# A change to a kernel

A Trainium2 kernel in Tile. Each change is traced through the code before it is run; then its result is given, and at the end why.

## The inputs

From the reference program:

~~~python
D_MODEL = 1024
BATCH = 1
SEQ = 256
DEPTH = 1
MEM_LEN = 256
CHUNK = 64
ML_HEADS = 4
ML_DV = D_MODEL // ML_HEADS
ML_DQK = ML_DV // 2
ML_QK_W = ML_HEADS * ML_DQK
ML_V_W = ML_HEADS * ML_DV
GDN_DK = 128
GDN_DV = 128
GDN_QK_HEADS = D_MODEL // GDN_DK
GDN_V_HEADS = 2 * GDN_QK_HEADS
GDN_QK_W = GDN_QK_HEADS * GDN_DK
GDN_V_W = GDN_V_HEADS * GDN_DV
GDN_CONV_CH = 2 * GDN_QK_W + GDN_V_W
CONV_K = 4
XA_HEADS = 4
XA_DH = D_MODEL // XA_HEADS
N_EXPERTS = 32
TOP_K = 4
D_EXPERT = D_MODEL
SWIGLU_LIMIT = 7.0
SWIGLU_ALPHA = 1.702
MOE_BLOCK = 256
DN_ALPHA = (2 * DEPTH) ** 0.25
DN_BETA = (8 * DEPTH) ** -0.25
LN_EPS = 1e-5
RMS_EPS = 1e-6
IN_SPLITS = (ML_QK_W, ML_QK_W, ML_V_W, ML_V_W, 2 * ML_HEADS,
             GDN_CONV_CH, GDN_V_W, GDN_V_HEADS, GDN_V_HEADS, D_MODEL, D_MODEL)
IN_W = sum(IN_SPLITS)
kernel_name = 'hybrid_mlstm_gdn_xattn_moe_deepnorm'
~~~

The reference program's inputs, by name, type and shape:

~~~text
x: float32 [1, 256, 1024]
mem: float32 [1, 256, 1024]
ln_in_g: float32 [1024]
ln_in_b: float32 [1024]
w_in: float32 [1, 1024, 11304]
ml_gate_bias: float32 [1, 8]
ml_norm_g: float32 [1, 1024]
gdn_conv_w: float32 [1, 4, 4096]
gdn_a_log: float32 [1, 16]
gdn_dt_bias: float32 [1, 16]
gdn_norm_g: float32 [1, 128]
w_branch_ml: float32 [1, 1024, 1024]
w_branch_gdn: float32 [1, 2048, 1024]
w_mix_out: float32 [1, 1024, 1024]
ln1_g: float32 [1, 1024]
ln1_b: float32 [1, 1024]
xa_wq: float32 [1, 1024, 1024]
xa_wk: float32 [1, 1024, 1024]
xa_wv: float32 [1, 1024, 1024]
xa_wo: float32 [1, 1024, 1024]
ln2_g: float32 [1, 1024]
ln2_b: float32 [1, 1024]
w_router: float32 [1, 1024, 32]
b_router: float32 [1, 32]
w_gu: float32 [1, 32, 1024, 2048]
b_gu: float32 [1, 32, 2048]
w_dn: float32 [1, 32, 1024, 1024]
b_dn: float32 [1, 32, 1024]
ln3_g: float32 [1, 1024]
ln3_b: float32 [1, 1024]
~~~

## The kernel

This version passes the check below. Parts that the changes do not touch are left out, as marked.

~~~python
from contextlib import ExitStack
import concourse.bass as bass
import concourse.tile as tile
from concourse import mybir
from concourse._compat import with_exitstack
F32 = mybir.dt.float32
F32R = mybir.dt.float32r
BF16 = mybir.dt.bfloat16
I32 = mybir.dt.int32
U32 = mybir.dt.uint32
AF = mybir.ActivationFunctionType
OP = mybir.AluOpType
AX = mybir.AxisListType
PSUM = bass.MemoryType.PSUM
DRAM = bass.MemoryType.DRAM
S = 256
D = 1024
KT = 8
CH = 64
NCH = S // CH
HQ = 8
# ... lines 22 to 53 left out
        self.first, self.last, self.evac, self.before, self.after = first, last, evac, before, after
        self.ps, self.half_evac = None, None
@with_exitstack
def tile_layer(ctx: ExitStack, tc: tile.TileContext, A, out, stop=None):
# ... lines 58 to 67 left out
    sm = ctx.enter_context(tc.tile_pool(name="small", bufs=2))
# ... lines 69 to 75 left out
    mk_pool = lctx.enter_context(tc.tile_pool(name="mix_small", bufs=1))
    def ps_proj(name):
        return psum.tile([128, 512], F32, name=name, tag="pp", bufs=3)
    def ps_misc(name):
        return psum.tile([128, 512], F32, name=name, tag="pt", bufs=5)
    def a1(shape, dt, name):
        return act1.tile(shape, dt, name=name, tag="a1")
    def a2(shape, dt, name):
        return act2.tile(shape, dt, name=name, tag="a2")
# ... lines 85 to 92 left out
    def load(b, by_cols=False):
        b.raw = wpool.tile([128, KT, 256], F32, name="w_raw", tag="w_raw", bufs=2)
        b.hi, b.lo = [], []
        for c in range(2 if by_cols else 0):
            cs = slice(c * 128, (c + 1) * 128)
# ... lines 98 to 103 left out
    def split_part(b, c):
# ... lines 105 to 110 left out
        nc.scalar.copy(hi, raw)
# ... lines 112 to 114 left out
    def half(b, c, ks=None):
        xh, xl = b.x
        if b.ps is None:
            if b.last and not b.half_evac:
                b.ps = ps_proj("ps_proj").rearrange("p (c t) -> p c t", c=2)
            else:
                b.ps = [ps_proj("ps_proj0")[:, :256], ps_misc("ps_proj1")[:, :256]]
        cs = slice(c * 128, (c + 1) * 128)
        o = b.ps[c] if isinstance(b.ps, list) else b.ps[:, c]
        for k in ks or range(KT):
            st, sp = b.first and k == 0, b.last and k == KT - 1
            if b.tm:
                wh, wl = b.hi[k // 4][:, k % 4], b.lo[k // 4][:, k % 4]
                nc.tensor.matmul(o, xh[:, k, cs], wh, start=st, stop=False, skip_group_check=True)
                nc.tensor.matmul(o, xh[:, k, cs], wl, start=False, stop=False, skip_group_check=True)
                nc.tensor.matmul(o, xl[:, k, cs], wh, start=False, stop=sp, skip_group_check=True)
            else:
                wh, wl = b.hi[c][:, k], b.lo[c][:, k]
                nc.tensor.matmul(o, wh, xh[:, k], start=st, stop=False, skip_group_check=True)
# ... lines 134 to 141 left out
    def drain(g):
        if g in sides:
            for _ in g:
# ... lines 145 to 184 left out
    def evac_now(gen):
        for _ in gen:
            pass
    ident = const.tile([128, 128], F32, name="ident")
    imj = mk_pool.tile([128, 128], F32, name="imj")
# ... lines 190 to 205 left out
    def affine_col(dst, src, g, b, on_act):
        if on_act:
            nc.scalar.activation(dst, src, AF.Identity, bias=b, scale=g)
        else:
            nc.vector.tensor_scalar(dst, src, g, b, op0=OP.mult, op1=OP.add)
    def transpose_split(src, hi, lo, gb=None):
        for kp in range(KT // 2):
            ps = ps_misc("ps_tr").rearrange("p (k t) -> p k t", k=2)
# ... lines 214 to 221 left out
                    c = 2 * kp + k
                    affine_col(h[:, k], ps[:, k], gb[:, c:c + 1], gb[:, 8 + c:9 + c], bool(k))
            nc.scalar.copy(hi[:, 2 * kp:2 * kp + 2], h)
            nc.vector.tensor_sub(lo[:, 2 * kp:2 * kp + 2], h, hi[:, 2 * kp:2 * kp + 2])
            yield
    def gen_affine(gb, g, b, n):
        bcast_row(gb[:, 0], g)
        bcast_row(gb[:, 1], b)
        for _ in range(n):
            yield
        for t in range(2):
            yield
            nc.vector.tensor_mul(hres[:, t], hres[:, t], gb[:, 0])
            yield
            nc.vector.tensor_add(hres[:, t], hres[:, t], gb[:, 1])
    def small_params():
        P = {}
        P["gb_r"] = t2([16, 128], "gb_r")
        for i, nm in enumerate(("ln_in_g", "ln_in_b")):
            nc.gpsimd.dma_start(P["gb_r"][8 * i:8 * i + 8], A[nm].rearrange("(k p) -> k p", p=128))
        rb = P["rb"] = mk_pool.tile([128, 2], F32, name="rb")
        nc.gpsimd.memset(rb, 0.0)
        def col(dst, ap, off, n, step):
            nc.gpsimd.dma_start(dst, bass.AP(tensor=ap.tensor, offset=ap.offset + off, ap=[[step, n], [1, 1]]))
        col(rb[0:4, 0:1], A["ml_gate_bias"], 0, 4, 1)
        col(rb[64:68, 0:1], A["ml_gate_bias"], 4, 4, 1)
        for par in range(2):
            col(rb[96 + 8 * par:104 + 8 * par, 0:1], A["gdn_dt_bias"], par, 8, 2)
            col(rb[96 + 8 * par:104 + 8 * par, 1:2], A["gdn_a_log"], par, 8, 2)
        P["smif"] = mk_pool.tile([128, KT, 8], F32, name="smif")
        P["sgab"] = mk_pool.tile([128, KT, 32], F32, name="sgab")
        nc.gpsimd.dma_start(P["smif"], w_in[:, MIF0:MIF0 + 8].rearrange("(k p) c -> p k c", p=128))
        nc.gpsimd.dma_start(P["sgab"], w_in[:, GA0:GA0 + 32].rearrange("(k p) c -> p k c", p=128))
        P["cw_r"] = t2([128, 128], "cw_r")
        nc.gpsimd.dma_start(P["cw_r"], A["gdn_conv_w"][0].rearrange("j (t c) -> (j t) c", c=128))
        P["ng_r"] = t2([9, 128], "ng_r")
        nc.gpsimd.dma_start(P["ng_r"][0:8], A["ml_norm_g"][0].rearrange("(t c) -> t c", c=128))
        nc.gpsimd.dma_start(P["ng_r"][8:9], A["gdn_norm_g"])
        return P
    P = small_params()
    wsm = a2([128, KT, 128], F32, "wsm")
    wsm_s = a2([128, 2, KT, 128], F32R, "wsm_s")
    wsm_hi, wsm_lo = wsm_s[:, 0], wsm_s[:, 1]
    nc.gpsimd.memset(wsm, 0.0)
    mask128 = mk_pool.tile([128, 128], F32, name="mask128")
    nc.vector.tensor_scalar(mask128, imj, 0.0, NEG, op0=OP.is_lt, op1=OP.mult)
    mask_t = mk_pool.tile([128, CH], F32, name="mask_t")
    mask_n = mk_pool.tile([128, CH], F32, name="mask_n")
    for par in range(2):
        q = slice(par * 64, par * 64 + 64)
# ... lines 272 to 285 stand in the diff
    nc.gpsimd.tensor_copy(wsm[:, :, 0:4], P["smif"][:, :, 0:4])
    nc.gpsimd.tensor_copy(wsm[:, :, 64:68], P["smif"][:, :, 4:8])
    gab = P["sgab"].rearrange("p k (w h two) -> p k w two h", w=2, two=2)
    for par in range(2):
        nc.gpsimd.tensor_copy(wsm[:, :, 96 + 8 * par:104 + 8 * par], gab[:, :, 0, par])
        nc.gpsimd.tensor_copy(wsm[:, :, 32 + 8 * par:40 + 8 * par], gab[:, :, 1, par])
    hT_hi = a1([128, KT, S], F32R, "hT_hi")
    hT_lo = a1([128, KT, S], F32R, "hT_lo")
    memT_hi = a1([128, KT, S], F32R, "memT_hi")
    memT_lo = a1([128, KT, S], F32R, "memT_lo")
    kT_sp = a1([128, KT, S], F32, "kT_sp")
    kT_d = dram.tile([128, KT * S], F32, name="kT_d")
    memT_d = dram.tile([2, 128, KT * S], F32R, name="memT_d")
    C = {}
    def gen_ln_in():
        st = sm.tile([128, 2, 2, 6], F32, name="ln_st0")
        mv = sm.tile([128, 2, 4], F32, name="ln_mv0")
        for _ in range(LY0):
            yield
        for t in range(2):
            for i in range(2):
                nc.vector.bn_stats(st[:, t, i], hres[:, t, i * 512:(i + 1) * 512])
            nc.vector.bn_aggr(mv[:, t, 0:2], st[:, t])
        nc.scalar.activation(mv[:, :, 2], mv[:, :, 1], AF.Sqrt, bias=eps_ln)
        nc.vector.reciprocal(mv[:, :, 3], mv[:, :, 2])
        for _ in range(LY1):
            yield
        for t in range(2):
            nc.vector.tensor_scalar(hres[:, t], hres[:, t], mv[:, t, 0:1], mv[:, t, 3:4], op0=OP.subtract, op1=OP.mult)
        pg = ps_misc("ps_gbin")
        nc.tensor.transpose(pg[:, :16], P["gb_r"], ident[:16, :16])
        gbc = mk_pool.tile([128, 16], F32, name="gbc_in")
        nc.vector.tensor_copy(gbc, pg[:, :16])
        for _ in range(LY):
            yield
        for i, _ in enumerate(transpose_split(hres, hT_hi, hT_lo, gbc)):
            if i % LK == LK - 1:
                yield
    def ev_xk(u):
        def f(ps):
            nc.scalar.copy(kT_sp[:, 2 * u:2 * u + 2], ps)
            if u == 3:
                for i, m in enumerate((memT_hi, memT_lo)):
                    nc.gpsimd.dma_start(memT_d[i], m.rearrange("p k t -> p (k t)"))
                nc.gpsimd.dma_start(kT_d, kT_sp.rearrange("p k t -> p (k t)"))
            return
            yield
        return f
    def gen_rows0():
        fac = C["fac"] = mk_pool.tile([128, 1], F32, name="fac")
        nc.scalar.activation(fac, P["rb"][:, 1:2], AF.Exp)
        nc.vector.tensor_scalar(fac, fac, -1.0, None, op0=OP.mult)
        nc.scalar.copy(wsm_hi, wsm)
        nc.vector.tensor_sub(wsm_lo, wsm, wsm_hi)
# ... lines 340 to 347 stand in the diff
        nc.tensor.transpose(pv[:, 128:137], P["ng_r"], ident[:9, :9])
        cw = C["cw"] = mk_pool.tile([128, 4, 32], F32, name="cw")
        nc.vector.tensor_copy(cw, pv[:, 0:128].rearrange("p (j t) -> p j t", j=4))
        ng = C["ng"] = mk_pool.tile([128, 9], F32, name="ng")
        nc.vector.tensor_copy(ng, pv[:, 128:137])
        return
        yield
    def gen_rows():
        rb, fac = P["rb"], C["fac"]
        ps = ps_misc("ps_small")
        for k in range(KT):
            nc.tensor.matmul(ps[:, :S], wsm_hi[:, k], hT_hi[:, k], start=k == 0, stop=False)
            nc.tensor.matmul(ps[:, :S], wsm_hi[:, k], hT_lo[:, k], start=False, stop=False)
            nc.tensor.matmul(ps[:, :S], wsm_lo[:, k], hT_hi[:, k], start=False, stop=k == KT - 1)
        stack = C["stack"] = mk_pool.tile([96, S], F32, name="stack")
        nc.vector.memset(stack, 0.0)
        L = slice(64, 112)
        R = a2([128, 8, S], F32, "row_tmp")
        rows, sp_u, sp_w, sp_l, cum, dmul = (R[:, i] for i in range(6))
        li = R[0:MH, 6]
        bcum = R[0:MH, 7]
        nc.vector.tensor_scalar(rows[L], ps[L, :S], rb[L, 0:1], sgn[L], op0=OP.add, op1=OP.mult)
        nc.vector.tensor_scalar(li, ps[0:4, :S], rb[0:4, 0:1], None, op0=OP.add)
        nc.scalar.activation(sp_w[L], rows[L], AF.Abs)
        nc.scalar.activation(sp_u[L], sp_w[L], AF.Exp, scale=-1.0)
        nc.vector.memset(dmul, 1.0)
        for c in range(NCH):
            nc.vector.memset(dmul[96:128, c * CH:c * CH + 1], 0.0)
        nc.vector.tensor_scalar(sp_w[L], sp_u[L], 1.0, None, op0=OP.add)
        for _ in range(RY[0]):
            yield
        nc.scalar.activation(sp_l[L], sp_w[L], AF.Ln)
        nc.vector.scalar_tensor_tensor(sp_u[L], sp_w[L], 1.0, sp_u[L], op0=OP.subtract, op1=OP.subtract)
        nc.vector.reciprocal(sp_w[L], sp_w[L])
        for _ in range(RY[1]):
            yield
        nc.scalar.activation(stack[32:48], ps[32:48, :S], AF.Sigmoid)
        nc.vector.tensor_mul(sp_u[L], sp_u[L], sp_w[L])
        nc.vector.tensor_sub(sp_l[L], sp_l[L], sp_u[L])
        nc.vector.scalar_tensor_tensor(rows[L], rows[L], 0.0, sp_l[L], op0=OP.max, op1=OP.add)
        nc.vector.tensor_scalar(rows[L], rows[L], fac[L], None, op0=OP.mult)
        nc.vector.tensor_tensor_scan(cum[L], dmul[L], rows[L], 0.0, op0=OP.mult, op1=OP.add)
# ... lines 390 to 396 stand in the diff
        nc.scalar.copy(bcum, cum[64:68])
        for _ in range(RY[3]):
# ... lines 399 to 413 stand in the diff
        for _ in range(RY[4]):
            yield
        ma = rows[0:MH]
        nc.vector.tensor_sub(ma, li, bcum)
        nc.vector.memset(sp_u[0:MH], 0.0)
        mc = sp_l[0:MH]
        nc.vector.tensor_tensor_scan(mc, sp_u[0:MH], ma, 0.0, op0=OP.add, op1=OP.max)
        mcs = C["mcs"] = mk_pool.tile([32 + MH, S], F32R, name="mcs")
        nc.gpsimd.memset(mcs.bitcast(F32), 0.0)
        nc.scalar.copy(mcs[0:MH], mc)
        mfl = sp_w[0:MH]
        nc.vector.tensor_add(mfl, bcum, mc)
        for _ in range(RY[5]):
            yield
        nc.vector.tensor_sub(mcs[32:32 + MH], mc, mcs[0:MH])
        pe = ps_misc("ps_gtot")
        pe1 = pe[:, :NCH * HV].rearrange("p (c h) -> p c h", c=NCH)
        for c in range(NCH):
            nc.tensor.matmul(pe1[:, c], gam[:, c * CH + CH - 1:c * CH + CH].to_broadcast([16, 128]),
                             r16.rearrange("r p h -> r h p"), start=True, stop=True)
        pc = pe[:, 128:144].rearrange("p (t q h) -> p t q h", t=2, q=2)
        for t in range(2):
            nc.tensor.transpose(pc[:, t, 0], ma[:, t * 128:(t + 1) * 128], ident[:MH, :MH])
            nc.tensor.transpose(pc[:, t, 1], mfl[:, t * 128:(t + 1) * 128], ident[:MH, :MH])
        egt = C["egt"] = mk_pool.tile([128, NCH, HV], F32, name="egt")
        nc.scalar.activation(egt, pe1, AF.Exp)
        mflo = C["mflo"] = mk_pool.tile([128, 2, MH], F32, name="mflo")
        nc.scalar.activation(mflo, pc[:, :, 1], AF.Exp, scale=-1.0)
        mcol = C["mcol"] = mk_pool.tile([128, 2, MH], F32, name="mcol")
        nc.vector.tensor_copy(mcol, pc[:, :, 0])
    def gen_decay():
        gcol, gam = C["gcol"], C["gsp"]
        e_t = C["e_t"] = a2([128, HQ, NCH, CH], F32, "e_t")
        e_n = C["e_n"] = a2([128, HQ, NCH, CH], F32, "e_n")
        et2 = e_t.rearrange("p h c i -> p (h c) i")
        en2 = e_n.rearrange("p h c i -> p (h c) i")
        for hp in range(4):
            pd = ps_misc("ps_dec").rearrange("p (h c i) -> p h c i", h=2, c=NCH)
# ... lines 452 to 463 stand in the diff
            ms = slice(16 * hp, 16 * hp + 16)
            nc.scalar.activation(en2[:, ms], en2[:, ms], AF.Exp)
            nc.scalar.activation(et2[:, ms], et2[:, ms], AF.Exp)
    kq, vP, kdt = [], [], []
    ss = mk_pool.tile([128, NCH, 16], F32, name="ss")
    one_col = mk_pool.tile([128, 63], F32, name="one_col")
    nc.gpsimd.memset(one_col, 0.0)
    nc.gpsimd.memset(one_col[:, 31:32], 1.0)
    ss_sel = mk_pool.tile([64, 8, 2], F32, name="ss_sel")
    nc.gpsimd.memset(ss_sel, 0.0)
    for hh in range(2):
        p = slice(32 * hh, 32 * hh + 8)
        nc.gpsimd.tensor_copy(ss_sel[p, :, hh], ident[p, p])
    b2 = mk_pool.tile([128, NCH, HQ], F32, name="b2")
    begam = mk_pool.tile([128, NCH, HQ], F32, name="begam")
    rbeta = mk_pool.tile([128, NCH, HQ], F32, name="rbeta")
    def conv_taps(ps, ch0):
        cw = C["cw"]
        y = t2([128, 2, S], "cv_y")
        for c in range(2):
            nc.scalar.activation(y[:, c], ps[:, c], AF.Copy, scale=cw[:, 3, ch0 + c:ch0 + c + 1])
        for j in range(1, 4):
            for c in range(2):
                nc.vector.scalar_tensor_tensor(y[:, c, j:], ps[:, c, :S - j], cw[:, 3 - j, ch0 + c:ch0 + c + 1],
                                               y[:, c, j:], op0=OP.mult, op1=OP.add)
        return y
    def ev_k(u, is_q):
        def f(ps):
            if not kq:
                for i in range(2):
                    kq.append(a2([128, 4, NCH, 2, CH], F32, f"kq{i}"))
                    kdt.append(a2([128, 4, NCH, 128], F32, f"kdt{i}"))
            y = conv_taps(ps, 2 * u + (0 if is_q else 8))
            yield
            g, h0 = u // 2, 2 * (u % 2)
            own = kq[g][:, h0:h0 + 2, :, int(is_q)].rearrange("p h c i -> p (h c) i")
            nc.scalar.activation(own, y.rearrange("p h (c i) -> p (h c) i", i=CH), AF.Silu)
            if not is_q:
                dup = a1([128, 8, 2, CH], F32, "kdup")
                nc.gpsimd.tensor_copy(dup, own[:, :, None, :].to_broadcast([128, 8, 2, CH]))
            sq = t2([128, 2, S], "k_sq")
            nc.scalar.activation(sq.rearrange("p h (c i) -> p (h c) i", i=CH), own, AF.Square)
            yield
            yield
            if "ps_ss" not in C:
                C["ps_ss"] = ps_misc("ps_ss")[:64, :S]
            r = u + (0 if is_q else 4)
            for hh in range(2):
                nc.tensor.matmul(C["ps_ss"][32 * hh:32 * hh + 32], one_col[:, 31 - r:63 - r], sq[:, hh],
                                 start=r == 0, stop=r == 7)
            if is_q:
                return
            for hh in range(2):
                if u == 3 and hh:
                    p = ps_misc("ps_ssc")[:, :NCH * 16].rearrange("p (c h) -> p c h", c=NCH)
                    for c in range(NCH):
                        for par in range(2):
                            nc.tensor.matmul(p[par * 64:par * 64 + 64, c], ss_r[:, c * CH:(c + 1) * CH],
                                             ss_sel.rearrange("r a b -> r (a b)"), start=True, stop=True)
                    nc.vector.tensor_copy(ss, p)
                pk = ps_misc("ps_kt").rearrange("p (c d) -> p c d", c=NCH)
# ... lines 525 to 529 left out
                if KD[2 * u + hh]:
                    nc.vector.tensor_mul(kdt[g][:, h0 + hh], pk,
                                         C["edec"][:, :, 2 * u + hh:2 * u + hh + 1].to_broadcast([128, NCH, 128]))
                for c in range(0 if KD[2 * u + hh] else NCH):
                    nc.scalar.activation(kdt[g][:, h0 + hh, c], pk[:, c], AF.Copy,
                                         scale=C["edec"][:, c, 2 * u + hh:2 * u + hh + 1])
                yield
        return f
    def gen_kk():
        e_t, e_n, gcol = C["e_t"], C["e_n"], C["gcol"]
        yield
        t = sm.tile([128, NCH, HQ], F32, name="b2_t")
        nc.vector.tensor_scalar(t, ss[:, :, HQ:], 1e-6, None, op0=OP.add)
        nc.vector.reciprocal(b2, t)
        nc.vector.tensor_mul(b2, b2, gcol[:, :, 1])
        nc.scalar.activation(t, t, AF.Sqrt)
        nc.vector.reciprocal(t, t)
        nc.vector.tensor_mul(rbeta, t, gcol[:, :, 1])
        nc.vector.tensor_mul(begam, b2, C["egam"])
        for hh in range(HQ):
            pk = ps_misc("ps_kk").rearrange("p (c w i) -> p c w i", c=NCH, w=2)
            kv = kq[hh // 4][:, hh % 4]
            for c in range(NCH):
                for par in range(2):
                    nc.tensor.matmul(pk[par * 64:par * 64 + 64, c], kv[:, c, 0], kv[:, c].rearrange("p w i -> p (w i)"),
                                     start=True, stop=True)
            nc.vector.tensor_mul(e_n[:, hh], e_n[:, hh], b2[:, :, hh][:, :, None].to_broadcast([128, NCH, CH]))
            nc.vector.tensor_mul(e_n[:, hh], e_n[:, hh], pk[:, :, 0])
            nc.vector.tensor_mul(e_t[:, hh], e_t[:, hh], pk[:, :, 1])
            yield
    def gen_inv():
        a_n = C["e_n"]
# ... lines 562 to 573 left out
        for _ in range(4):
            yield
        for j in range(31):
            n = 31 - j
            nc.vector.tensor_tensor(t1[:, :n, :j + 1], am[:, j + 1:, j:j + 1].to_broadcast([128, n, j + 1]),
                                    xm[:, j:j + 1, :j + 1].to_broadcast([128, n, j + 1]), op=OP.mult)
# ... lines 580 to 583 left out
        x_t = C["x_t"] = a2([128, HQ * NCH, CH], F32, "x_t")
        for par in range(2):
            nc.gpsimd.memset(x_t[par * 64 + 32:par * 64 + 64, :, 0:32], 0.0)
        xt_d = dram.tile([4, 32, 32, 32], F32, name="xt_d")
        x_d = dram.tile([2, 32, 32, 32], F32, name="x_d")
        nc.gpsimd.dma_start(xt_d.rearrange("q m j i -> (q m) j i"), xmt)
        for par in range(2):
            nc.gpsimd.dma_start(x_d[par], xm[par * 64:par * 64 + 32])
        x_n = [t2([128, 16, 32], "x_n") for _ in range(2)]
        for q in (1, 3, 0, 2):
            b = q % 2
            nc.gpsimd.dma_start(x_t[q * 32:(q + 1) * 32, :, b * 32:b * 32 + 32], xt_d[q].rearrange("m j i -> j m i"))
        for par in range(2):
            for hf in range(2):
                nc.gpsimd.dma_start(x_n[hf][par * 64:par * 64 + 32],
                                    x_d[par, hf * 16:hf * 16 + 16].rearrange("m i j -> i m j"))
        for _ in range(IY):
            yield
        for hf in range(2):
            ms = slice(hf * 16, hf * 16 + 16)
            w_s = t2([128, 16, 32], "w_s")
            pw = ps_misc("ps_w").rearrange("p (m i) -> p m i", i=32)
            for m in range(16):
                mm = hf * 16 + m
                for p0 in (0, 64):
                    nc.tensor.matmul(pw[p0:p0 + 32, m], an2[p0 + 32:p0 + 64, mm, 0:32], x_t[p0 + 32:p0 + 64, mm, 32:64],
                                     start=True, stop=True)
            for p0 in (0, 64):
                nc.vector.tensor_copy(w_s[p0:p0 + 32], pw[p0:p0 + 32])
            yield
            py = ps_misc("ps_y").rearrange("p (m i) -> p m i", i=32)
            for m in range(16):
                for p0 in (0, 64):
                    nc.tensor.matmul(py[p0:p0 + 32, m], x_n[hf][p0:p0 + 32, m], w_s[p0:p0 + 32, m], start=True, stop=True)
            for p0 in (0, 64):
                nc.vector.tensor_scalar(x_t[p0:p0 + 32, ms, 32:64], py[p0:p0 + 32], -1.0, None, op0=OP.mult)
            yield
    def ev_v(u):
        def f(ps):
            if not vP:
                for i in range(2):
                    vP.append(a2([128, 4, NCH, 128], F32, f"vP{i}"))
            y = conv_taps(ps, 16 + 2 * u)
            yield
            vt = t2([128, NCH, 2, CH], "v_t")
            nc.scalar.activation(vt.rearrange("p c a i -> p a c i"), y.rearrange("p a (c i) -> p a c i", i=CH), AF.Silu)
            yield
            yield
            pv = ps_misc("ps_vt").rearrange("p (c d) -> p c d", c=NCH)
            for c in range(NCH):
                nc.tensor.transpose(pv[:, c], vt[:, c].rearrange("p a i -> p (a i)"), ident)
            for c in range(NCH):
                nc.scalar.activation(vP[u // 4][:, u % 4, c], pv[:, c], AF.Copy, scale=rbeta[:, c, u:u + 1])
# ... lines 637 to 642 stand in the diff
        egam, egt = C["egam"], C["egt"]
        st = a2([128, HQ, 2, 128], F32, "state")
        for c in range(NCH):
            V = {}
            def key_state(g):
                gs = slice(4 * g, 4 * g + 4)
                p = ps_misc("ps_ks").rearrange("p (h d) -> p h d", h=4)
                for k in range(4):
                    for par in range(2):
                        nc.tensor.matmul(p[par * 64:par * 64 + 64, k], kq[g][:, k, c, 0], st[:, 4 * g + k, par],
                                         start=True, stop=True)
                t1 = t2([128, 4, 128], "sc_t")
                nc.vector.tensor_mul(t1, p, begam[:, c, gs][:, :, None].to_broadcast([128, 4, 128]))
                nc.vector.tensor_sub(vP[g][:, :, c], vP[g][:, :, c], t1)
            def solve(g):
                gs = slice(4 * g, 4 * g + 4)
                p = ps_misc("ps_vn").rearrange("p (h d) -> p h d", h=4)
# ... lines 660 to 666 stand in the diff
                    p = ps_misc("ps_qs").rearrange("p (h d) -> p h d", h=4)
                    for k in range(4):
                        for par in range(2):
                            nc.tensor.matmul(p[par * 64:par * 64 + 64, k], kq[g][:, k, c, 1], st[:, 4 * g + k, par],
                                             start=True, stop=True)
                    nc.vector.tensor_mul(vP[g][:, :, c], p, egam[:, c, gs][:, :, None].to_broadcast([128, 4, 128]))
            def update(g):
                gs = slice(4 * g, 4 * g + 4)
                if c + 1 < NCH:
                    if c:
                        nc.vector.tensor_mul(st[:, gs], st[:, gs],
                                             egt[:, c, 8 * g:8 * g + 8].rearrange("p (h a) -> p h a", a=2)[:, :, :, None]
                                             .to_broadcast([128, 4, 2, 128]))
# ... lines 680 to 686 stand in the diff
                            nc.vector.tensor_add(st[:, gs, par], st[:, gs, par], pd[par])
                        else:
                            nc.vector.tensor_copy(st[:, gs, par], pd[par])
            def output(g):
                gs = slice(4 * g, 4 * g + 4)
                o = vP[g][:, :, c]
# ... lines 693 to 700 stand in the diff
                    nc.vector.tensor_copy(o, p)
                osq = t2([128, 4, 128], "o_sq")
                nc.scalar.activation(osq, o, AF.Square)
                nc.vector.tensor_reduce(oss[:, c, gs], osq, axis=AX.X, op=OP.add)
            if c:
                key_state(0)
                yield
                key_state(1)
            solve(0)
            yield
            solve(1)
            update(0)
            yield
            update(1)
            output(0)
            yield
            output(1)
        t = sm.tile([128, NCH, HQ], F32, name="os_t")
        nc.vector.tensor_scalar(t, ss[:, :, :HQ], 128e-6, 128e-12, op0=OP.mult, op1=OP.add)
        nc.vector.scalar_tensor_tensor(t, oss, 1.0 / 128.0, t, op0=OP.mult, op1=OP.add)
        nc.scalar.activation(t, t, AF.Sqrt)
        nc.vector.reciprocal(t, t)
        oT = C["oT"] = [a2([128, KT, S], F32, f"oT{g}") for g in range(2)]
        for g in range(2):
            for c in range(NCH):
                o = vP[g][:, :, c]
                nc.vector.tensor_mul(o, o, t[:, c, 4 * g:4 * g + 4][:, :, None].to_broadcast([128, 4, 128]))
                yield
                p = ps_misc("ps_ot").rearrange("p (h a t) -> p h a t", h=4, a=2)
                for k in range(4):
                    nc.tensor.transpose(p[:, k].rearrange("p a t -> p (a t)"), o[:, k], ident)
                nc.scalar.activation(oT[g].rearrange("p (h a) t -> p h a t", a=2)[:, :, :, c * CH:(c + 1) * CH], p,
                                     AF.Copy, scale=C["ng"][:, 8:9])
    M = {}
    def ev_mqk(u):
        def f(ps):
            if "qk" not in M:
                M["qk"] = a1([128, 2, MH, S], F32, "mqk")
            nc.scalar.activation(M["qk"][:, u // 2, 2 * (u % 2):2 * (u % 2) + 2], ps, AF.Copy,
                                 scale=1.0 if u < 2 else 128.0 ** -0.5)
            return
            yield
        return f
    def ev_mv(u):
        def f(ps):
            if "v" not in M:
                M["v"] = a1([128, 2, MH, 256], F32, "mvt")
            nc.scalar.copy(M["v"][:, :, u], ps)
            return
            yield
        return f
    def gen_mlstm():
        mqk, mvt, mc, mcol, mflo = M["qk"], M["v"], C["mcs"], C["mcol"], C["mflo"]
        hm = M["h"] = a1([128, 2, D], F32, "hm")
        v4 = mk_pool.tile([128, 3, MH, 2], F32, name="ml_v")
        E = {}
        def scores(hd):
            pa = ps_misc("ps_crow")
            nc.tensor.matmul(pa[:, :S], sel_m[:, hd], mc, start=True, stop=True)
            pb = ps_misc("ps_ms")
# ... lines 761 to 763 left out
            nc.vector.tensor_scalar(e[:, 0:256], pa[:, 0:256], -1.0, mcol[:, 0, hd:hd + 1], op0=OP.mult, op1=OP.add)
            nc.vector.tensor_scalar(e[:, 256:384], pa[:, 128:256], -1.0, mcol[:, 1, hd:hd + 1], op0=OP.mult, op1=OP.add)
            ed = e.rearrange("p (a b) -> p a b", a=3)[:, 0::2]
            nc.vector.tensor_add(ed, ed, mask128[:, None, :].to_broadcast([128, 2, 128]))
# ... lines 768 to 770 left out
        def values(hd):
            e = E[hd]
            pn = ps_misc("ps_mn").rearrange("p (t d) -> p t d", t=2)
            pd = ps_misc("ps_md")
            for t in range(2):
# ... lines 776 to 778 left out
                for jt, p in enumerate(pj):
                    nc.tensor.matmul(pd[:, t:t + 1], p, ones[:, 0:1], start=jt == 0, stop=jt == t)
            d = v4[:, 0, hd]
            nc.scalar.activation(d, pd[:, 0:2], AF.Abs)
# ... lines 783 to 811 left out
    def ev_mo(u):
        def f(ps):
# ... lines 814 to 821 left out
            p = ps_misc("ps_hmT").rearrange("p (k t) -> p k t", k=2)
# ... lines 823 to 829 left out
            ks = slice(2 * u, 2 * u + 2)
            nc.scalar.copy(hi[:, ks], sg)
# ... lines 832 to 841 left out
    def ev_gz(u):
        def f(ps):
            drain(C["scan"])
            if len(og) <= u // 4:
                og.append((a2([128, KT, S], F32R, f"og_hi{u // 4}"), a2([128, KT, S], F32R, f"og_lo{u // 4}")))
# ... lines 847 to 849 left out
            ks = slice(2 * (u % 4), 2 * (u % 4) + 2)
            nc.vector.tensor_mul(sg, sg, C["oT"][u // 4][:, ks])
            yield
            nc.scalar.copy(hi[:, ks], sg)
# ... lines 854 to 864 left out
    def ev_yg(u):
        def f(ps):
# ... lines 867 to 869 left out
            ks = slice(2 * u, 2 * u + 2)
# ... lines 871 to 873 left out
            nc.scalar.copy(mT[0][:, ks], sg)
# ... lines 875 to 878 left out
    LN = {}
    def ev_res(which, u):
        def f(ps, t=slice(0, 2)):
            if which not in LN:
                LN[which] = (sm.tile([128, 2, 4, 6], F32, name=f"ln_st{which}"), sm.tile([128, 2, 4], F32, name=f"ln_mv{which}"))
            cs = slice(u * 256, (u + 1) * 256)
            nc.vector.scalar_tensor_tensor(hres[:, t, cs], hres[:, t, cs], ALPHA, ps, op0=OP.mult, op1=OP.add)
            for i in (range(2) if isinstance(t, slice) else [t]):
# ... lines 887 to 890 left out
    def ev_norm(which):
        def f(ps, t):
            for _ in ev_res(which, 3)(ps, t):
                pass
            st, mv = LN[which]
            nc.vector.bn_aggr(mv[:, t, 0:2], st[:, t])
            nc.scalar.activation(mv[:, t, 2:3], mv[:, t, 1:2], AF.Sqrt, bias=eps_ln)
            nc.vector.reciprocal(mv[:, t, 3:4], mv[:, t, 2:3])
            nc.vector.tensor_scalar(hres[:, t], hres[:, t], mv[:, t, 0:1], mv[:, t, 3:4], op0=OP.subtract, op1=OP.mult)
# ... lines 900 to 927 left out
    def spin(n):
        for _ in range(n):
            nc.tensor.matmul(idle[:, :128], ident, ident, start=True, stop=True)
    spin(SPIN[0])
    trs = [ps_misc("ps_tr").rearrange("p (k t) -> p k t", k=2) for _ in range(4)]
# ... lines 933 to 936 left out
    for i, ps in enumerate(trs):
        ks = slice(2 * i, 2 * i + 2)
        nc.scalar.copy(memT_hi[:, ks], ps)
# ... lines 940 to 947 left out
    def start_kk():
        def g():
            yield from gen_kk()
            yield from gen_inv()
            while C.get("v_done", 0) < HQ:
# ... lines 953 to 1011 left out
    def load_expert_tile():
# ... lines 1013 to 1030 left out
        else:
            k = i - 8
            for q in range(2) if n == NE * 12 - 1 else [slice(0, 2)]:
# ... lines 1034 to 1057 left out
    def gen_ln1():
        pg2 = ps_misc("ps_g2")
# ... lines 1060 to 1063 left out
        for _ in range(LN1Y):
# ... lines 1065 to 1070 left out
    def gen_router():
        pb = ps_misc("ps_rb")
# ... lines 1073 to 1079 left out
        nc.vector.tensor_reduce(id4, ident.rearrange("p (g e) -> p e g", g=4), axis=AX.X, op=OP.add)
        RT["w"] = wr
        nc.vector.tensor_mul(wr, wr, gbc[:, 16:24][:, :, None].to_broadcast([128, KT, NE]))
        yield
        dg = RT["dg"] = [t2([128, 4, 128], "diag") for _ in range(2)]
# ... lines 1085 to 1088 left out
    def ev_xv(u):
        def f(ps):
            if "v" not in XA:
                XA["v"] = a1([128, 2, D], F32, "xv")
            nc.scalar.copy(XA["v"][:, :, u * 256:(u + 1) * 256], ps)
# ... lines 1094 to 1096 left out
    def attention(hd, q):
# ... lines 1098 to 1100 left out
        pss = ps_misc("ps_xs").rearrange("p (t m) -> p t m", t=2)
# ... lines 1102 to 1114 left out
        ppt = ps_misc("ps_xpt").rearrange("p (m t) -> p m t", m=2)
# ... lines 1116 to 1119 left out
        nc.scalar.copy(pT, ppt)
        yield
        po = ps_misc("ps_xo").rearrange("p (d t) -> p d t", d=2)
# ... lines 1123 to 1126 left out
        ks = slice(2 * hd, 2 * hd + 2)
        nc.scalar.copy(XA["o"][0][:, ks], po)
# ... lines 1129 to 1150 left out
        b.before = fetch(R1)
# ... lines 1152 to 1162 left out
    for b in wo_b[:2]:
        b.ps = [(ps_proj if b is wo_b[0] else ps_misc)("ps_proj%d" % c)[:, :256] for c in range(2)]
# ... lines 1165 to 1179 left out
    wo_b[2].ps = [(ps_misc if c else ps_proj)("ps_proj%d" % c)[:, :256] for c in range(2)]
# ... lines 1181 to 1200 left out
    moe = ctx.enter_context(tc.tile_pool(name="moe", bufs=1, reuse_waits="tile"))
# ... lines 1202 to 1205 left out
    def to_zT(t, ps2):
        for kq in range(2):
# ... lines 1208 to 1211 left out
            (nc.vector.tensor_copy if t and kq else nc.scalar.copy)(zT[:, 4 * kq:4 * kq + 4, t * 128:(t + 1) * 128], ps)
    def logits(t, ps):
        for k in range(KT):
            q = slice(k % 4 * NE, k % 4 * NE + NE)
            nc.tensor.matmul(ps[q, 0:128], RT["w"][:, k], zT[:, k, t * 128:(t + 1) * 128], start=k < 4, stop=k >= 4,
                             tile_position=(0, k % 4 * NE))
        row = t2([128, 128], "lg_r")
# ... lines 1219 to 1224 left out
    to_zT(0, [ps_misc("ps_zT") for _ in range(2)])
# ... lines 1226 to 1229 left out
    def ps_x(name):
        return psum.tile([128, 512], F32, name=name, tag="px", bufs=2)
# ... lines 1232 to 1241 left out
    def gu_bias(e, i):
        w = ps_gu("ps_u" if i else "ps_g")
        for n in range(2):
            g = 2 * i + n
            nc.tensor.matmul(w[n * 64:n * 64 + 64],
                             ident[g * 32:(g + 1) * 32, g * 32 + e:g * 32 + e + 1].to_broadcast([NE, CAP]),
# ... lines 1248 to 1260 left out
    def selection(b, t):
        if b not in XG:
            XG[b] = (moe.tile([128, 2, EB, CAP], F32, name="oh"), moe.tile([128, KT, EB, CAP], F32, name="xg"), {})
        nc.vector.tensor_tensor(XG[b][0][:, t], io64[:, None, :].to_broadcast([128, EB, CAP]),
                                pos[:, t, b * EB:(b + 1) * EB][:, :, None].to_broadcast([128, EB, CAP]), op=OP.is_equal)
# ... lines 1266 to 1282 left out
    def choose(t, lg):
        nc.vector.max(top[:, t], lg)
        nc.vector.max_index(tix[:, t], top[:, t], lg)
        nc.vector.tensor_tensor(oh4[:, t], io32[:, None, :].to_broadcast([128, 4, NE]),
                                tix[:, t, 0:4][:, :, None].to_broadcast([128, 4, NE]), op=OP.is_equal)
        with nc.allow_low_precision("counts of 0 and 1"):
            nc.vector.tensor_reduce(rtb[:, t], oh4[:, t].rearrange("p k e -> p e k"), axis=AX.X, op=OP.add)
    def slots(t):
        nc.tensor.matmul(pp[:, t], tri, rtb[:, t], start=not t, stop=True, skip_group_check=True)
        nc.vector.scalar_tensor_tensor(pos[:, t], pp[:, t], 1.0, rtb[:, t], op0=OP.add, op1=OP.mult)
# ... lines 1293 to 1296 left out
    to_zT(1, [ps_gu("ps_zT") for _ in range(2)])
# ... lines 1298 to 1317 left out
    def gather_rest():
# ... lines 1319 to 1323 left out
        nc.scalar.copy(cnt, pp[:, 2])
# ... lines 1325 to 1335 left out
    def gates():
        nc.vector.tensor_tensor(w4, top[:, :, 0:4], top[:, :, 0:1].to_broadcast([128, 2, 4]), op=OP.subtract)
        nc.scalar.activation(w4, w4, AF.Exp)
        nc.vector.tensor_reduce(wsum[:, :, 0], w4, axis=AX.X, op=OP.add)
        nc.vector.reciprocal(wsum[:, :, 1], wsum[:, :, 0])
        nc.vector.tensor_mul(w4, w4, wsum[:, :, 1:2].to_broadcast([128, 2, 4]))
        for t in range(2):
            nc.vector.tensor_mul(oh4[:, t], oh4[:, t], w4[:, t][:, :, None].to_broadcast([128, 4, NE]))
        nc.vector.tensor_reduce(gate, oh4.rearrange("p t k e -> p t e k"), axis=AX.X, op=OP.add)
        nc.vector.tensor_scalar(ov, cnt, float(CAP), None, op0=OP.is_gt)
        nc.vector.memset(zr32, 0.0)
        nc.vector.tensor_tensor_scan(rank, zr32, ov, 0.0, op0=OP.add, op1=OP.add)
        nc.vector.tensor_copy(nov, rank[0:1, NE - 1:NE])
        nc.vector.scalar_tensor_tensor(gov, pos, float(CAP), gate, op0=OP.is_gt, op1=OP.mult)
    def gates_transposed():
# ... lines 1351 to 1354 left out
        nc.vector.tensor_copy(g2[:, :, :, 0:NE], gate[:, :, None, :].to_broadcast([128, 2, 2, NE]))
# ... lines 1356 to 1359 left out
    def swiglu(pg, pu):
        g = t2([128, 512], "sw_g")
        nc.vector.tensor_scalar(g, pg, 7.0, None, op0=OP.min)
# ... lines 1363 to 1366 left out
        nc.vector.scalar_tensor_tensor(g, u, 1.0, g, op0=OP.add, op1=OP.mult)
        nc.vector.tensor_mul(g, g, sg)
        return g
    def combine(e, ct, y, ts=range(2)):
        for t in ts:
            for n in range(2):
                q = slice(n * 64, n * 64 + 64)
# ... lines 1374 to 1379 left out
    def last_norm(gb3, yo):
# ... lines 1381 to 1385 left out
        def scaled(t, n):
            ns = slice(n * 512, (n + 1) * 512)
            nc.vector.scalar_tensor_tensor(yo[:, t, ns], pacc[t][n], mv3[:, t, 0:1], gb3[:, 0, ns],
                                           op0=OP.subtract, op1=OP.mult)
        def shifted(t, n):
            ns = slice(n * 512, (n + 1) * 512)
            nc.vector.scalar_tensor_tensor(yo[:, t, ns], yo[:, t, ns], sd3[:, t:t + 1], gb3[:, 1, ns],
                                           op0=OP.mult, op1=OP.add)
        def store(t, n):
            ns = slice(n * 512, (n + 1) * 512)
# ... lines 1396 to 1415 left out
    def overflow(n_ov, cur, ovt, brow, ovw):
        hT, aT = ovt[:, 0], ovt[:, 1]
        sel = moe.tile([128, NE], F32, name="ov_sel")
        gc = moe.tile([128, 4], F32, name="ov_gc")
        scr = moe.tile([128, NE], F32, name="ov_scr")
        eid = moe.tile([1, 1], I32, name="ov_eid")
        with tc.For_i(0, n_ov, 1):
            nc.vector.scalar_tensor_tensor(sel, rank, cur, ov, op0=OP.is_equal, op1=OP.mult)
            nc.vector.tensor_scalar(cur, cur, 1.0, None, op0=OP.add)
            for t in range(2):
                nc.vector.scalar_tensor_tensor(scr, gov[:, t], 1.0, sel, op0=OP.mult, op1=OP.mult,
                                               accum_out=gc[:, t:t + 1])
            nc.vector.scalar_tensor_tensor(scr, io32, 1.0, sel, op0=OP.mult, op1=OP.mult, accum_out=gc[:, 2:3])
            nc.vector.tensor_copy(eid, gc[0:1, 2:3])
# ... lines 1430 to 1432 left out
            for t in range(2):
# ... lines 1434 to 1439 left out
                for j in range(2):
# ... lines 1441 to 1456 left out
                    nc.scalar.copy(aT[:, 4 * j:4 * j + 4].rearrange("p b s -> p (b s)"), pa)
# ... lines 1458 to 1464 left out
                for n in range(2):
                    ysb = t2([128, 512], "ov_ys")
                    nc.scalar.activation(ysb, py[n], AF.Copy, scale=gc[:, t:t + 1])
                    nc.vector.tensor_add(pacc[t][n], pacc[t][n], ysb)
            last_norm(gb3, yo)
    def front(e):
# ... lines 1471 to 1474 left out
        def gated():
            for t in range(2):
                nc.vector.tensor_scalar(og[:, t], oh[:, t, ei:ei + 1].to_broadcast([128, 2, CAP]),
# ... lines 1478 to 1480 left out
        pg, pu = [gu_bias(e, i) for i in range(2)] if e else gu0
        for k in range(KT):
            for w, c0 in ((pg, 0), (pu, D)):
# ... lines 1484 to 1499 left out
        a = swiglu(pg, pu)
        if e == 0:
            for t in range(2):
                for n in range(2):
                    q = slice(n * 64, n * 64 + 33)
# ... lines 1505 to 1507 left out
    def turn(a):
# ... lines 1509 to 1513 left out
        nc.scalar.copy(aT.rearrange("p b n s -> p (b n s)"), pa)
# ... lines 1515 to 1522 left out
    def down(e, aT):
        wt = W["t"]
        py = ps_x("ps_y")
# ... lines 1526 to 1531 left out
        nc.scalar.copy(y, py)
        return y
    aT = ct = None
    for e in range(NE):
        while W["n"] < min(NE * 12, 12 * e + 8 + RING - (e == 0)):
            load_expert_tile()
        if e == NE - 1:
# ... lines 1539 to 1548 left out
            ovw = [a1([128, 2 * D], F32, "ov_w") for _ in range(2)]
# ... lines 1550 to 1583 left out
~~~

## The check

Each version is built for the chip and then run in the instruction-level simulator with its race detector on. The run must end, and the outputs must be finite and agree with the reference within bounds. A version can fail by a data race, a semaphore race, a deadlock, NaN or inf, wrong values, a read of memory that it has not written, or a refusal by the build. The simulator fills memory that was never written with NaN and refuses most reads of bytes that still belong to an earlier tile. Tile gives a tile its slot at its first write; tiles of one tag take their slots in the order in which the code first writes them, while other ready work may be reordered; a deadlock over slots is found when the kernel is built. The race detector takes semaphore waits and drains, with what follows from them, as order. Queue order serves between TensorE's matmuls and transposes, except in the row-tile case below; on another engine it does not order a compute instruction's write after an earlier compute instruction's read, whatever the distance. It also counts as data races, when nothing orders them, two engines on one PSUM bank and 32-partition quadrant, reads included; two matmuls from different row tiles of one tiling mode into one bank and quadrant; and two Pool instructions in which different Q7 cores both read or both write the same 16 partitions, the cores being counted from each operand's start partition. A wait on an engine's compute instruction covers its earlier compute instructions. Most reads of SBUF or PSUM bytes last written under another tensor's name are refused, padding included.

## Change 1, to the kernel above

~~~diff
--- before.py
+++ after.py
@@ -272,14 +272,21 @@
         nc.vector.tensor_scalar(mask_t[q], imj[q, par * 64:par * 64 + 64], 0.0, NEG, op0=OP.is_lt, op1=OP.mult)
         nc.vector.tensor_scalar(mask_n[q], imj[q, par * 64:par * 64 + 64], 0.0, NEG, op0=OP.is_ge, op1=OP.mult)
     sel_m = mk_pool.tile([32 + MH, MH, 128], F32R, name="sel_m")
-    sel_t = a2([48, HQ * 128 + S], F32R, "sel_p")
-    sel_p = sel_t[:, :HQ * 128].rearrange("r (h a j) -> r h a j", h=HQ, a=2)
+    sel_t = a2([48, 3 * HQ // 2 * 128 + S], F32R, "sel_p")
+    sel_p = sel_t[:, :3 * HQ // 2 * 128].rearrange("r (h a j) -> r h a j", h=3 * HQ // 2, a=2)
     r16 = mk_pool.tile([16, 2, HQ], F32, name="r16")
     nc.vector.tensor_copy(r16, ident[:16, :16].rearrange("r (p h) -> r p h", p=2))
-    rst = mk_pool.tile([96, 2, 3, HQ], F32, name="rst")
+    r16x = mk_pool.tile([16, 2, HQ], F32, name="r16x")
+    for par in range(2):
+        for od in range(2):
+            nc.vector.tensor_copy(r16x.rearrange("r p (h o) -> r p h o", o=2)[:, par, :, od],
+                                  r16.rearrange("r p (h o) -> r p h o", o=2)[:, par ^ od, :, od])
+    rst = mk_pool.tile([96, 2, 5, HQ], F32, name="rst")
     nc.vector.memset(rst, 0.0)
     for q in range(3):
         nc.vector.tensor_copy(rst[32 * q:32 * q + 16, :, q, :], r16)
+    for q in (0, 2):
+        nc.vector.tensor_copy(rst[32 * q:32 * q + 16, :, 3 + q // 2, :], r16x)
     sgn = mk_pool.tile([128, 1], F32, name="sgn")
     nc.vector.memset(sgn[:96], -1.0)
     nc.vector.memset(sgn[96:], 1.0)
@@ -340,8 +347,10 @@
         nc.gpsimd.memset(sel_t.bitcast(F32), 0.0)
         nc.gpsimd.memset(sel_m.bitcast(F32), 0.0)
         for q in (0, 32):
-            nc.gpsimd.tensor_copy(sel_p[q:q + 16],
-                                  r16.rearrange("r p h -> r h p")[:, :, :, None].to_broadcast([16, HQ, 2, 64]))
+            nc.gpsimd.tensor_copy(sel_p[q:q + 16, :HQ],
+                                  r16x.rearrange("r p h -> r h p")[:, :, :, None].to_broadcast([16, HQ, 2, 64]))
+            nc.gpsimd.tensor_copy(sel_p[q:q + 16, HQ:],
+                                  r16.rearrange("r p (h o) -> r o h p", o=2)[:, 1, :, :, None].to_broadcast([16, HQ // 2, 2, 64]))
             nc.gpsimd.tensor_copy(sel_m[q:q + MH], ident[:MH, :MH][:, :, None].to_broadcast([MH, MH, 128]))
         pv = ps_misc("ps_vec")
         nc.tensor.transpose(pv[:, 0:128], P["cw_r"], ident)
@@ -390,7 +399,7 @@
         for _ in range(RY[2]):
             yield
         nc.scalar.copy(stack[0:16], cum[96:112])
-        gsp = C["gsp"] = sel_t[:, HQ * 128:]
+        gsp = C["gsp"] = sel_t[:, 3 * HQ // 2 * 128:]
         nc.scalar.copy(gsp[0:16], stack[0:16])
         nc.vector.tensor_copy(stack[64:80].rearrange("r (c i) -> r c i", i=CH),
                               cum[96:112].rearrange("r (c i) -> r c i", i=CH)[:, :, CH - 1:CH].to_broadcast([16, NCH, CH]))
@@ -399,15 +408,15 @@
             yield
         gam = stack[0:16]
         nc.vector.tensor_sub(gsp[32:48], gam, gsp[0:16])
-        pg = ps_misc("ps_gcol")[:, :NCH * 24].rearrange("p (c q h) -> p c q h", c=NCH, q=3)
+        pg = ps_misc("ps_gcol")[:, :NCH * 40].rearrange("p (c q h) -> p c q h", c=NCH, q=5)
         for c in range(NCH):
             for par in range(2):
                 nc.tensor.matmul(pg[par * 64:par * 64 + 64, c], stack[:, c * CH:(c + 1) * CH],
                                  rst[:, par], start=True, stop=True)
-        gcol = C["gcol"] = mk_pool.tile([128, NCH, 3, HQ], F32, name="gcol")
+        gcol = C["gcol"] = mk_pool.tile([128, NCH, 5, HQ], F32, name="gcol")
         nc.vector.tensor_copy(gcol, pg)
         edec = C["edec"] = mk_pool.tile([128, NCH, HQ], F32, name="edec")
-        nc.vector.tensor_sub(edec, gcol[:, :, 2], gcol[:, :, 0])
+        nc.vector.tensor_sub(edec, gcol[:, :, 4], gcol[:, :, 3])
         nc.scalar.activation(edec, edec, AF.Exp)
         egam = C["egam"] = mk_pool.tile([128, NCH, HQ], F32, name="egam")
         nc.scalar.activation(egam, gcol[:, :, 0], AF.Exp)
@@ -452,12 +461,18 @@
             for k in range(2):
                 nc.tensor.matmul(pd[:, k], sel_p[:, 2 * hp + k].rearrange("r a j -> r (a j)"), gam,
                                  start=True, stop=True)
+            px = ps_misc("ps_dex")[:, :S].rearrange("p (c i) -> p c i", c=NCH)
+            nc.tensor.matmul(px, sel_p[:, HQ + hp].rearrange("r a j -> r (a j)"), gam, start=True, stop=True)
             hs = slice(2 * hp, 2 * hp + 2)
-            gc = gcol[:, :, 0, hs].rearrange("p c h -> p h c")
+            gc = gcol[:, :, 3, hs].rearrange("p c h -> p h c")
             nc.vector.tensor_tensor(e_t[:, hs], pd, gc[:, :, :, None].to_broadcast([128, 2, NCH, CH]), op=OP.subtract)
             ms = slice(8 * hp, 8 * hp + 8)
-            nc.vector.scalar_tensor_tensor(en2[:, ms], et2[:, ms], -1.0, mask_n[:, None, :].to_broadcast([128, 8, CH]),
+            nc.vector.tensor_tensor(e_n[:, 2 * hp + 1], gcol[:, :, 0, 2 * hp + 1][:, :, None].to_broadcast([128, NCH, CH]), px,
+                                    op=OP.subtract)
+            nc.vector.scalar_tensor_tensor(e_n[:, 2 * hp], e_t[:, 2 * hp], -1.0, mask_n[:, None, :].to_broadcast([128, NCH, CH]),
                                            op0=OP.mult, op1=OP.add)
+            nc.vector.tensor_tensor(e_n[:, 2 * hp + 1], e_n[:, 2 * hp + 1], mask_n[:, None, :].to_broadcast([128, NCH, CH]),
+                                    op=OP.add)
             nc.vector.tensor_tensor(et2[:, ms], et2[:, ms], mask_t[:, None, :].to_broadcast([128, 8, CH]), op=OP.add)
             yield
         for hp in range(2):
@@ -637,6 +652,8 @@
             C["v_done"] = C.get("v_done", 0) + 1
         return f
     oss = mk_pool.tile([128, NCH, HQ], F32, name="oss")
+    def place(k, par):
+        return slice((par ^ (k % 2)) * 64, (par ^ (k % 2)) * 64 + 64)
     def gen_scan():
         x_t = C["x_t"].rearrange("p (h c) i -> p h c i", h=HQ)
         attn = C["e_t"]
@@ -660,7 +677,7 @@
                 for k in range(4):
                     for par in range(2):
                         q = slice(par * 64, par * 64 + 64)
-                        nc.tensor.matmul(p[q, k], x_t[q, 4 * g + k, c], vP[g][q, k, c], start=True, stop=True)
+                        nc.tensor.matmul(p[place(k, par), k], x_t[q, 4 * g + k, c], vP[g][q, k, c], start=True, stop=True)
                 V[g] = t2([128, 4, 128], "vn")
                 nc.scalar.copy(V[g], p)
                 if c:
@@ -680,7 +697,7 @@
                     pd = [ps_misc("ps_ds").rearrange("p (h d) -> p h d", h=4) for _ in range(2)]
                     for k in range(4):
                         for par in range(2):
-                            q = slice(par * 64, par * 64 + 64)
+                            q = place(k, par)
                             nc.tensor.matmul(pd[par][:, k], kdt[g][q, k, c], V[g][q, k], start=True, stop=True)
                     for par in range(2):
                         if c:
@@ -693,8 +710,9 @@
                 p = ps_misc("ps_o").rearrange("p (h d) -> p h d", h=4)
                 for k in range(4):
                     for par in range(2):
-                        q = slice(par * 64, par * 64 + 64)
-                        nc.tensor.matmul(p[q, k], attn[q, 4 * g + k, c], V[g][q, k], start=True, stop=True)
+                        q = place(k, par)
+                        nc.tensor.matmul(p[par * 64:par * 64 + 64, k], attn[q, 4 * g + k, c], V[g][q, k],
+                                         start=True, stop=True)
                 if c:
                     nc.vector.tensor_add(o, o, p)
                 else:
~~~

### Trace

1. The hunks, in order.
- H1: `sel_t` (tag a2, F32R) widens from 8·128+256 to 12·128+256 columns. New `r16x` [16,2,8]. `rst` grows to 5 slots, with slots 3 and 4 filled from `r16x`.
- H2: GpSimd fills `sel_p[:, :8]` from `r16x` and `sel_p[:, 8:12]` from the odd heads of `r16`.
- H3: `gsp` moves to column 1536.
- H4: `pg` uses 160 columns, `gcol` has 5 slots, `edec` reads slots 4 and 3.
- H5: new tile `ps_dex` (tag pt) with one matmul. `e_t` uses slot 3. `e_n` is split by even and odd head.
- H6: `place(k, par)` gives the half `par ^ (k%2)`.
- H7: the `solve` output in `ps_vn` goes to `place`.
- H8: the `update` operands are read at `place`.
- H9: the `output` operands are read at `place`, and the output goes to half `par` of `ps_o`.

2. Space. `sel_t` takes 1792·4 = 7168 B. The tag already holds `e_t` at 8·4·64·4 = 8192 B, so its slot size is unchanged. `pg` needs 4·40 = 160 ≤ 512 columns. In `gen_decay` each trip holds `pd` and `px`, two of the five pt slots, and both are read before the `yield`.

3. `r16x`. `r16[r,p,h]` is 1 for r = 8p+h. The four copies (par, od) = (0,0), (0,1), (1,0), (1,1) cover the whole tile, giving `r16x[r,par,h] = r16[r, par^(h%2), h]`. `rst` is zeroed first. For q=0, rows 0:16 fill slot 3 (swapped gamma). For q=2, rows 64:80 fill slot 3+1 = 4 (swapped chunk total). Then `edec` = slot 4 − slot 3 is in the swapped layout, which is how `kdt` is read in H8. The `kdup` copy duplicates k over both halves; the transposes that fill `pk` are left out.

4. `sel_p`. `memset(sel_t.bitcast(F32), 0.0)` covers all 1792 columns, so rows 16:32 are zero under the same name. For the second copy, `"r p (h o) -> r o h p"` indexed at `[:, 1]` gives [16,4,2], broadcast to [16,4,2,64], matching `sel_p[q:q+16, 8:]`. Is this a Q7 conflict? The new copy and its neighbour both write partitions q:q+16 from start q, so the core count is the same. Both read a partition 0:16 source from start 0. Between these two, no two different cores meet on one 16-partition group.

5. `gen_decay` values, hp=0. Head 0 has `pd` and `gc` unswapped, and `e_n[:,0] = -e_t[:,0] + mask_n` is traced before `mask_t` is added. Head 1 has `e_t` swapped on both terms. Its `e_n` = `gcol[:,:,0,1]` − `px`, where `px` comes from `sel_p[:, 8]`, the unswapped head 1. That is the negation of the old `pd − gc`. For hp=3, `sel_p[:, 11]` is head 7, the last index. `gen_kk` multiplies `e_t` by `pk[:,:,1]`, which both halves get from identical operands, so the swap does not disturb it. Each new VectorE op has at most one PSUM input, and its SBUF inputs start at partition 0.

6. Scan values. For odd k, `solve` puts parity par in half 1−par of `V`. `update` reads `kdt` and `V` from that half into `pd[par]`. `output` reads `attn` and `V` there and writes half par. `4*g+k` has the parity of k. The arithmetic holds if the accesses are ordered.

7. Tiles in `solve`. The Trainium skill page "TensorE: Matmul & The Clock Gate" states that the row tile comes from the operands' start partition and the column tile from the output's start partition. It also states that matmuls with different row groups overlap in the array. `p = ps_misc("ps_vn")` is [128,512] fp32, one 2 KiB bank. All eight matmuls have K=64 and M=64, which is one tiling mode.

Before the change, with `p[q,k]`:
- par=0: row tile 0, output partitions 0:64.
- par=1: row tile 64, output partitions 64:128.
Each quadrant was written by a single row tile.

After the change, for c=0, g=0:
- k=0, par=0: row tile 0, output 0:64, columns 0:128.
- k=0, par=1: row tile 64, output 64:128, columns 0:128.
- k=1, par=0: row tile 0, `place` = half 1, output 64:128, columns 128:256.
- k=1, par=1: row tile 64, output 0:64, columns 128:256.
- k=2 repeats k=0 at columns 256:384; k=3 repeats k=1 at 384:512.

8. Does one bank and quadrant now take two row tiles? The second matmul (row tile 64) and the third (row tile 0) are adjacent, and both write quadrants 2 and 3 of this bank. Quadrants 0 and 1 get row tile 0 from the first matmul and row tile 64 from the fourth. The columns differ, but the Trainium skill page "PSUM — Partial Sum Buffer" states that another address in the same bank and quadrant still collides. It adds that different row tiles may not access one bank together unless software synchronises them.

9. What could order them? The loop body holds only the matmul, with no drain or manual dependency. Tile gives two TensorE instructions queue order only, and the check does not accept that across row tiles. A wait on another engine's instruction would serve only if that instruction came after the second matmul. For c=0 the inputs `x_t` and `vP` come from `gen_inv` and `ev_v`, which do not depend on these matmuls. The first reader, `nc.scalar.copy(V[g], p)`, follows all eight. The pair is therefore unordered, and it matches the check's named race.

10. Would the build stop earlier on row tile 0 with column tile 64? The position is derived from start partitions 0 and 64, both among the allowed values. `gen_inv` prints a similar offset, with operands at `p0+32` and output at `p0`. The operands are legal, so the kernel reaches the simulator.

11. `update`, c=0. `pd[0]` is one bank, written on all 128 partitions (M=128, K=64). Before, it took row tile 0 only. Now the sequence into `pd[0]` is k=0 from row tile 0, k=1 from row tile 64, k=2 from 0, k=3 from 64. `pd[1]` gets the mirror sequence. This is a second race of the same kind, for c = 0, 1, 2.

12. `output`. Half 0 of `ps_o` gets row tile 0 at k=0 and row tile 64 at k=1, in one bank and the same quadrants. This is a third instance, on every chunk through c=3.

13. Weighing. Steps 2 to 6 show that space, first writes and arithmetic close. Steps 8, 9, 11 and 12 show matmuls from row tiles 0 and 64 writing one bank and quadrant with only queue order between them. This holds on every schedule, because it follows from the addresses and, by step 9, from a loop with no drain or wait that orders the pair. The first instance is `solve(0)` at c=0, between the k=0, par=1 and k=1, par=0 matmuls into `ps_vn`; `ps_ds` and `ps_o` follow. The forecast is a data race, reported as a PSUM bank conflict across row tiles.

Verdict before the run: it fails with a data race (chance of passing: 5 in 100).

### Result

The version failed with a data race.

~~~text
PsumBankConflict: PSUM bank conflict (core 0): PE WRITE(ps_vn_3127) and the earlier PE WRITE(ps_vn_3127) both use PSUM bank 5, partitions 64-95, and nothing orders them: the earlier instruction is PE instruction #1952 and engine PE is only synchronized with PE instructions through #1864. PSUM collision: two Tensor Engine matmuls from different row tiles (stationary operands at SBUF partitions 64 and 0, tiling mode 64x64) write the same PSUM bank quadrant (partitions 64-127 and 64-127) without ordering. The PE array runs different row tiles of one tiling mode concurrently; on trn2 this is NRT error 1004 (PSUM_COLLISION) at 4 or more fp32 columns per matmul and silently wrong sums at 1-2 columns.
Prior Instruction I-3129 :  PE Matmult wait:S[Pool_49]>=33 out=[dt.float32@ps_vn_3127_set+32768:[[512, 64], [1, 128]]] in=[dt.float32@vP0_1403_set+131072:[[2048, 64], [1, 128]], dt.float32@x_t_2619_set+131072:[[2048, 64], [1, 64]]] start_tensor_calc=True stop_tensor_calc=True tile_size=(64, 64) tile_position=(64, 64) 
Current Instruction I-3130 :  PE Matmult out=[dt.float32@ps_vn_3127_set+32896:[[512, 64], [1, 128]]] in=[dt.float32@vP0_1403_set+512:[[2048, 64], [1, 128]], dt.float32@x_t_2619_set+256:[[2048, 64], [1, 64]]] start_tensor_calc=True stop_tensor_calc=True tile_size=(64, 64) tile_position=(0, 64) 
~~~

## Trying a fix

Step 8 found this pair: I-3129 (tile position (64, 64)) and I-3130 (tile position (0, 64)) write partitions 64-127 of `ps_vn_3127`, bank 5. Steps 11 and 12 name the same slip in `ps_ds` and `ps_o`. Each bank and quadrant needs one row tile.

~~~diff
--- before.py
+++ after.py
@@ -674,11 +674,14 @@
             def solve(g):
                 gs = slice(4 * g, 4 * g + 4)
-                p = ps_misc("ps_vn").rearrange("p (h d) -> p h d", h=4)
+                p = [ps_misc("ps_vn").rearrange("p (h d) -> p h d", h=4) for _ in range(2)]
                 for k in range(4):
                     for par in range(2):
                         q = slice(par * 64, par * 64 + 64)
-                        nc.tensor.matmul(p[place(k, par), k], x_t[q, 4 * g + k, c], vP[g][q, k, c], start=True, stop=True)
+                        nc.tensor.matmul(p[k % 2][place(k, par), k], x_t[q, 4 * g + k, c], vP[g][q, k, c],
+                                         start=True, stop=True)
                 V[g] = t2([128, 4, 128], "vn")
-                nc.scalar.copy(V[g], p)
+                for od in range(2):
+                    nc.scalar.copy(V[g].rearrange("p (h o) d -> p h o d", o=2)[:, :, od],
+                                   p[od].rearrange("p (h o) d -> p h o d", o=2)[:, :, od])
                 if c:
                     p = ps_misc("ps_qs").rearrange("p (h d) -> p h d", h=4)
@@ -699,23 +702,29 @@
                         for par in range(2):
                             q = place(k, par)
-                            nc.tensor.matmul(pd[par][:, k], kdt[g][q, k, c], V[g][q, k], start=True, stop=True)
+                            nc.tensor.matmul(pd[par ^ (k % 2)][:, k], kdt[g][q, k, c], V[g][q, k], start=True, stop=True)
                     for par in range(2):
-                        if c:
-                            nc.vector.tensor_add(st[:, gs, par], st[:, gs, par], pd[par])
-                        else:
-                            nc.vector.tensor_copy(st[:, gs, par], pd[par])
+                        for od in range(2):
+                            sv = st[:, gs, par].rearrange("p (h o) d -> p h o d", o=2)[:, :, od]
+                            dv = pd[par ^ od].rearrange("p (h o) d -> p h o d", o=2)[:, :, od]
+                            if c:
+                                nc.vector.tensor_add(sv, sv, dv)
+                            else:
+                                nc.vector.tensor_copy(sv, dv)
             def output(g):
                 gs = slice(4 * g, 4 * g + 4)
                 o = vP[g][:, :, c]
-                p = ps_misc("ps_o").rearrange("p (h d) -> p h d", h=4)
+                p = [ps_misc("ps_o").rearrange("p (h d) -> p h d", h=4) for _ in range(2)]
                 for k in range(4):
                     for par in range(2):
                         q = place(k, par)
-                        nc.tensor.matmul(p[par * 64:par * 64 + 64, k], attn[q, 4 * g + k, c], V[g][q, k],
+                        nc.tensor.matmul(p[k % 2][par * 64:par * 64 + 64, k], attn[q, 4 * g + k, c], V[g][q, k],
                                          start=True, stop=True)
-                if c:
-                    nc.vector.tensor_add(o, o, p)
-                else:
-                    nc.vector.tensor_copy(o, p)
+                for od in range(2):
+                    ov_ = o.rearrange("p (h o) d -> p h o d", o=2)[:, :, od]
+                    pv_ = p[od].rearrange("p (h o) d -> p h o d", o=2)[:, :, od]
+                    if c:
+                        nc.vector.tensor_add(ov_, ov_, pv_)
+                    else:
+                        nc.vector.tensor_copy(ov_, pv_)
                 osq = t2([128, 4, 128], "o_sq")
                 nc.scalar.activation(osq, o, AF.Square)
~~~

`ps_vn` and `ps_o` split by head parity, and `pd` is indexed by row half, so every quadrant of each bank has one row tile until its readers release it. The readers pick the same heads, so the sums stay put. `solve` and `output` now hold two of five `pt` slots, as `update` already did. A slot deadlock through left-out holders, or a numerical fault that the race hid, is the remaining risk; both look small. Chance of passing: 85 in 100.

The patched version passed the check.

The pass confirms that giving each bank and quadrant one row tile removes the reported race, with no slot deadlock and right values. It is a cure: `place` stays and no explicit wait is written. `solve` and `output` each take one more `pt` slot; for c above 0 `solve` also writes `ps_qs`, so it can hold three and not only the two that the try counts. Their outputs are split over two tiles, and their reads and those of `update` are split by parity. "needs one row tile" is too strong, since ordering the writes would also serve. No hunk was run alone, and no chip ran it.

## Why change 1 failed

The rule stands in the Trainium skill page "PSUM — Partial Sum Buffer": matmuls from different row tiles of one tiling mode must not write one bank and quadrant unsynchronised, whatever their columns. Before the change, `p[q, k]` tied the output half to the operand half, and `pd[par]` was chosen by the operand half, so each quadrant saw one row tile.

A chip would be harmed: that page reports error 1004 from 4 fp32 columns per matmul, and these write 128. No chip run is shown.

The trace in hindsight. Steps 7 and 8 decided it, naming the exact pair in the message. Step 9's claim of no ordering holds, since the second matmul of the pair carries no wait.

The result settles step 10: row tile 0 with column tile 64 builds. The races of steps 11 and 12 were not reached in the failing run, as the simulator stopped at `ps_vn`; the patched version removes both, and its pass also bears out the arithmetic of steps 5 and 6. Step 2 rested on the left-out `act2` pool. Step 3 rested on the left-out transposes into `pk`. Step 12's chunk count rested on the calls printed in `gen_scan`.

To carry over. When a change decouples a row-tiled matmul's output partitions, or its choice of PSUM tile, from its operands' start partition, list the row tiles writing each bank and quadrant. Two row tiles of one tiling mode there collide even at disjoint columns, unless something orders them.
